# A change to a kernel

A Trainium2 kernel in Tile. Each change is traced through the code before it is run; then its result is given, and at the end why.

## The inputs

From the reference program:

~~~python
D_MODEL = 1024
BATCH = 1
SEQ = 256
DEPTH = 2
N_HEADS = 16
HEAD_DIM = D_MODEL // N_HEADS
D_FF = ((8 * D_MODEL // 3 + 127) // 128) * 128
CONV_WIDTH = 3
CHUNK = 64
Q_BLOCK = 128
N_A_LAYERS = DEPTH // 2
N_B_LAYERS = DEPTH - N_A_LAYERS
RMS_EPS = 1e-6
FORGET_BIAS = 3.0
N_MIXERS = 2
N_ATTN_LAYERS = (DEPTH + 1) // 2
N_REC_LAYERS = DEPTH // 2
HEAD_DIM_2 = 64
N_HEADS_2 = D_MODEL // HEAD_DIM_2
N_KV_HEADS = 2
GROUP = N_HEADS_2 // N_KV_HEADS
ATTN_WIDTH = N_HEADS_2 * HEAD_DIM_2
KV_WIDTH = N_KV_HEADS * HEAD_DIM_2
ATTN_IN = 2 * ATTN_WIDTH + 2 * KV_WIDTH
WINDOW = 128
ATTN_BLOCK = 128
ROPE_THETA = 500000.0
ROPE_DIM = HEAD_DIM_2 // 4
REC_HEADS = 8
REC_KEY_DIM = 128
REC_VALUE_DIM = D_MODEL // REC_HEADS
FORGET_DIM = REC_HEADS * REC_KEY_DIM
REC_WIDTH = REC_HEADS * REC_VALUE_DIM
REC_IN = 2 * FORGET_DIM + 2 * REC_WIDTH
REC_CHUNK = 32
NORM_EPS = 1e-6
_drawn_inputs = setup_inputs
def setup_inputs(seed=0):
    out = dict(first_inputs(seed))
    for name, value in second_inputs(seed + 1).items():
        if name != "x":
            out[name + "_2"] = value
    return out
def setup_inputs(seed=0):
    import zlib
    import numpy as np
    out = dict(_drawn_inputs(seed))
    spreads = {}
    factors = {'pre_norm_w_2': 3.141,
     'post_norm_w_2': 4.831,
     'attn_sinks_2': 5.254,
     'rec_lb_logits_2': 2.802,
     'rec_gnorm_w_2': 27.207,
     'attn_b_out_2': 8.0}
    for name, (base, spread) in spreads.items():
        noise = np.random.default_rng([zlib.crc32(name.encode()), seed]).standard_normal(out[name].shape)
        drawn = base * np.exp(spread * noise) if base else spread * noise
        out[name] = __import__('jax').numpy.asarray(drawn.astype(out[name].dtype))
    for name, factor in factors.items():
        out[name] = (out[name] * factor).astype(out[name].dtype)
    return out
~~~

## The kernel

This version passes the check below. Parts that the changes do not touch are left out, as marked.

~~~python
from contextlib import ExitStack
import numpy as np
import concourse.bass as bass
import concourse.tile as tile
from concourse import mybir
from concourse._compat import with_exitstack
F32 = mybir.dt.float32
F32R = mybir.dt.float32r
BF16 = mybir.dt.bfloat16
U8 = mybir.dt.uint8
I32 = mybir.dt.int32
AF = mybir.ActivationFunctionType
ALU = mybir.AluOpType
AX = mybir.AxisListType
P = 128
T = 256
D = 1024
KC = D // P
H = 16
DH = 64
DFF = 2816
NFF = DFF // P
EPS = 1e-6
NEG = -1.0e30
PCOLS = {}
_off = 0
for _n, _w in (
    ("sb_pre", 8), ("sb_post", 8), ("kv_g", 8), ("fox_pre", 8), ("fox_post", 8),
    ("ffn_pre0", 8), ("ffn_pre1", 8), ("ffn_post0", 8), ("ffn_post1", 8),
    ("pre2_0", 8), ("pre2_1", 8), ("post2_0", 8), ("post2_1", 8), ("b_out", 8),
    ("lg0", 8), ("lg1", 8), ("bq", 8), ("bz", 8), ("bk", 1), ("bv", 1),
    ("gn", 1), ("sinks", 16), ("b_f", 1),
    ("cw0", 4 * 2 * NFF), ("cw1", 4 * 2 * NFF),
):
    PCOLS[_n] = (_off, _w)
    _off += _w
NPAR = _off
LEVELS = (1, 2, 4, 8, 16, 32, 64)
@with_exitstack
def tile_model(
    ctx: ExitStack, tc, x_t, par, pos, cf, cb, cm,
    w_qkv, w_o, w_kv, w_f, w_fq, w_fo, w_up, w_dn, w_ain, w_aout, w_rin, w_rout,
    out, dbg=None,
):
    nc = tc.nc
    V, S, G, PE = nc.vector, nc.scalar, nc.gpsimd, nc.tensor
    const = ctx.enter_context(tc.tile_pool(name="const", bufs=1))
    wraw = ctx.enter_context(tc.tile_pool(name="wraw", bufs=3))
# ... lines 49 to 55 stand in the diff
        return big.tile([P, KC, T], dt, tag="set", name=name, bufs=6)
    def t2(name, shape=(P, 2, T), dt=F32):
        return tmp.tile(list(shape), dt, tag="t2", name=name, bufs=16)
    hx = big.tile([P, KC, T], F32, tag="h", name="hx", bufs=2)
    pt = const.tile([P, NPAR], F32, name="pt")
    cft = const.tile([P, 4 * P + 2], F32, name="cft")
    cbt = const.tile([P, 9 * P + H], BF16, name="cbt")
    cmt = const.tile([P, 8, P], U8, name="cmt")
    rc, rs, rcq, rsq = [const.tile([P, T], F32, name=n) for n in ("rc", "rs", "rcq", "rsq")]
    wfh = const.tile([P, KC, H], F32R, name="wfh")
    wfl = const.tile([P, KC, H], F32R, name="wfl")
    mhalf = const.tile([P, 1], F32, name="mhalf")
    warm = const.tile([P, T], BF16, name="warm")
    NP0 = 160
    def first_loads():
        nc.scalar.dma_start(pt[:, 0:NP0], par[:, 0:NP0])
        raws = feed.start()
        for q in range(4):
            nc.sync.dma_start(hx[:, 2 * q:2 * q + 2], x_t[:, 2 * q:2 * q + 2])
            for i in range(2):
                c = slice(q * 512, q * 512 + 512)
                (nc.scalar if q == 0 and i == 0 else nc.sync).dma_start(raws[i][:, c], srcs[i][:, c])
        V.memset(mhalf, -0.5)
        V.memset(warm, 1.0)
    def more_loads():
        nc.sync.dma_start(cft, cf)
        feed.load()
        nc.sync.dma_start(pt[:, NP0:], par[:, NP0:])
        stage = act_set(F32, "stage").rearrange("p c t -> p (c t)")
        nc.sync.dma_start(stage[:, 0:9 * P + H], cb)
# ... lines 86 to 90 left out
        def casts():
            V.tensor_copy(cbt, stage[:, 0:9 * P + H])
# ... lines 93 to 96 left out
    ident = cft[:, 0:P]
# ... lines 98 to 102 left out
    identb = cbt[:, 0:P]
    m_strict = cbt[:, P:2 * P]
    m_causal = cbt[:, 2 * P:3 * P]
    m_gqa = cbt[:, 3 * P:6 * P]
    m_fox = cbt[:, 6 * P:9 * P]
    sel = cbt[:, 9 * P:9 * P + H]
    def pc(name, i=0, n=1):
        o, w = PCOLS[name]
        return pt[:, o + i:o + i + n]
# ... lines 112 to 118 left out
    def ffn_srcs(layer):
        r, d = [], 0
        for j in range(NFF):
            r.append(w_up[layer, j])
            if j >= 5 and j % 2 == 1:
                r.append(w_dn[layer, d])
# ... lines 125 to 138 left out
    class Feed:
        def __init__(self):
# ... lines 141 to 146 left out
            self.done = set()
            self.late = None
        def load(self):
            while self.loaded < NG and self.loaded < self.split // 2 + NR and self.late is None:
# ... lines 151 to 162 left out
        def quarter(self, q):
            for i in range(2):
                p, c = 2 * i + q // 2, slice(q % 2 * 512, q % 2 * 512 + 512)
                raw = self.raw[i][:, q * 512:q * 512 + 512]
                S.copy(self.hi[p][:, c], raw)
                V.tensor_tensor(self.lo[p][:, c], raw, self.hi[p][:, c].bitcast(F32), op=ALU.subtract)
            self.split = q + 1
        def flush(self):
            if self.late is not None:
# ... lines 172 to 174 left out
        def pump(self, n=1):
            for _ in range(n):
# ... lines 177 to 179 left out
                if i >= NG or (p >= NH and (p - NH) not in self.done):
# ... lines 181 to 185 left out
                S.copy(self.hi[p], raw)
# ... lines 187 to 192 left out
        def need(self, p):
# ... lines 194 to 197 left out
            if self.late is not None and self.late[0] == p:
                self.flush()
    feed = Feed()
    class Gran:
# ... lines 202 to 213 left out
        def end(self, half):
            feed.done.add(2 * self.i + half)
    class Lazy:
        def __init__(self, f):
            self.f, self.v = f, None
        def __call__(self):
            if self.v is None:
                self.v = self.f()
            return self.v
    def mm3(o, wh, wl, ah, al, first, last, tok=False, part=None):
        ps = [(wh, ah), (wl, ah), (wh, al)]
        for i in {None: (0, 1, 2), 0: (0, 1), 1: (2,)}[part]:
            w, x_ = ps[i][::-1] if tok else ps[i]
            PE.matmul(o, w, x_, start=(first and i == 0), stop=(last and i == 2), skip_group_check=True)
    def cols_unit(gr, bk, a, j, k, tok, part=None):
        def f():
            wh, wl = gr.get(k)
            ah, al = a
            c = slice(j * P, (j + 1) * P)
# ... lines 233 to 240 left out
    def cols(a, tok=False, then=None):
        gr, bk = Gran(KC), Lazy(bank)
        us = [cols_unit(gr, bk, a, j, k, tok) for k in range(KC) for j in range(2)]
        if then is not None:
            us.append(lambda: then(bk()))
        return us
    def cols_outer(a, toks):
        gs = [(Gran(KC), Lazy(bank)) for _ in toks]
        per = [[cols_unit(gr, bk, a, j, k, tok, part) for part in range(2)
                for (gr, bk), tok in zip(gs, toks) for j in range(2)] for k in range(KC)]
        return per, [bk for _, bk in gs]
    def rows_unit(gr, acc, kk, c, act, first, last):
        def f():
            wh, wl = gr.get(kk)
            ah, al = act
            cs = slice(c * P, (c + 1) * P)
# ... lines 257 to 268 left out
    def spread(us, fs, step=2):
        step = min(step, len(us) // max(len(fs), 1))
        assert step > 0
        r = []
        for i, u in enumerate(us):
            r.append(u)
            if i % step == step - 1 and i // step < len(fs):
                r.append(fs[i // step])
        return r
    cnt = [0]
    def run(units, slots=(), pool=0):
        n, m, done = len(units), len(slots), 0
        for i, u in enumerate(units):
            while done < m and done * n <= i * m:
                for f in slots[done]:
                    f()
                done += 1
            u()
            cnt[0] += 1
            feed.pool = pool - i
            if cnt[0] % 4 == 0:
                feed.pump()
        feed.pool = 0
        for sl in slots[done:]:
            for f in sl:
                f()
    def pipeline(items, stride, offs, start=lambda i: 0):
        m = len(items) - 1
        slots = [[] for _ in range(start(m) + m * stride + offs[max(len(st) for st in items) - 1] + 1)]
        for i, st in enumerate(items):
            for s, f in enumerate(st):
                slots[start(i) + i * stride + offs[s]].append(f)
        return slots
    def place(slots, n, unit, stages, step=1):
        at = -(-(unit + 1) * len(slots) // n)
# ... lines 304 to 311 left out
    class SumSq:
        def __init__(self):
            self.run, self.tail, self.b = None, [], None
        def add(self, src, bias=0.0, tail=False):
# ... lines 316 to 343 left out
        G.tensor_tensor(r, r, mhalf.to_broadcast([P, n]), op=ALU.pow)
# ... lines 345 to 351 left out
    def enter(chunk, gains, toks, table=None, before=None):
        sets = [(act_set(F32R, "ah"), act_set(F32R, "al")) for _ in gains]
        per, bks = cols_outer(sets[0], toks)
# ... lines 355 to 385 left out
        sl = [[], [lambda: ssq.cols(True)], [inv], [], [rows_mm], [lambda: V.tensor_copy(rstd, box[0])]]
# ... lines 387 to 389 left out
    def leave(h, acc, last_units, g, bias=None, last=False):
# ... lines 391 to 410 left out
        if last:
            rs_ = tmp.tile([P, T], F32, tag="rstd", name="rb", bufs=2)
            S.copy(rs_, rb)
            for E, c, n in ((V, 0, 2), (G, 2, 1), (V, 3, 2), (G, 5, 1), (V, 6, 1), (V, 7, 1)):
                c = slice(c, c + n)
                t = t2("rt", (P, n, T))
                rr = (rs_ if E is G else rb).rearrange("p (o t) -> p o t", o=1).to_broadcast([P, n, T])
                E.tensor_tensor(t, hn[:, c], rr, op=ALU.mult)
                E.tensor_tensor(t, t, h[:, c], op=ALU.add)
                (nc.scalar if E is G else nc.sync).dma_start(out[:, c], t)
            return
        keep_warm(WARM[1])
        def chunk(c):
            t = tmp.tile([P, T], F32, tag="rt", name="rt", bufs=2)
            V.tensor_tensor(t, hn[:, c], rb, op=ALU.mult)
            V.tensor_tensor(hn[:, c], t, h[:, c], op=ALU.add)
            return hn[:, c]
        return hn, chunk
    def bc2(r):
        return r.rearrange("p (o t) -> p o t", o=1).to_broadcast([P, 2, T])
    def split2(src, hi, lo):
        S.copy(hi, src)
        V.tensor_tensor(lo, src, hi.bitcast(F32), op=ALU.subtract)
    def split_stages(src, hi, lo):
        return [lambda: S.copy(hi, src()),
                lambda: V.tensor_tensor(lo, src(), hi.bitcast(F32), op=ALU.subtract)]
    def acc_banks():
        return [bank() for _ in range(4)]
    dbgs = [0]
    def debug(h):
        if dbg is not None:
# ... lines 442 to 447 left out
    def rope_angles():
        ang, n = t2("ang", (P, T)), t2("rn", (P, T))
        def s0():
            V.tensor_copy(ang, rcq.bitcast(I32))
            V.tensor_scalar(ang, ang, invf, None, op0=ALU.mult)
            V.tensor_scalar(n, ang, float(1 / (2 * np.pi)), MAGIC, op0=ALU.mult, op1=ALU.add)
        def s1():
            V.tensor_scalar(n, n, MAGIC, None, op0=ALU.subtract)
            V.scalar_tensor_tensor(rs, n, -TWO_PI_1, ang, op0=ALU.mult, op1=ALU.add)
            V.scalar_tensor_tensor(rs, n, -TWO_PI_2, rs, op0=ALU.mult, op1=ALU.add)
        def s2():
            V.scalar_tensor_tensor(rs, n, -TWO_PI_3, rs, op0=ALU.mult, op1=ALU.add)
# ... lines 460 to 462 left out
        def s4():
            V.tensor_scalar(rc, rc, -1.0, float(np.pi / 2), op0=ALU.mult, op1=ALU.add)
# ... lines 465 to 470 left out
        V.tensor_scalar(rs, rs, rsgn, None, op0=ALU.mult)
        V.tensor_scalar(rcq, rc, 0.125, None, op0=ALU.mult)
        V.tensor_scalar(rsq, rs, 0.125, None, op0=ALU.mult)
# ... lines 474 to 476 left out
    def lower_bounds():
        w = tmp.tile([P, 8, KC], F32, tag="lb", name="lb", bufs=1)
        l0, l1 = pc("lg0", 0, 8), pc("lg1", 0, 8)
# ... lines 480 to 483 left out
        def s1():
            S.activation(w[:, 1:3], w[:, 1:3], AF.Exp)
        def s2():
            V.tensor_tensor(w[:, 3], w[:, 1], w[:, 2], op=ALU.add)
            V.reciprocal(w[:, 3], w[:, 3])
# ... lines 489 to 491 left out
        def s4():
            V.tensor_tensor(w[:, 4], w[:, 1], w[:, 2], op=ALU.add)
            V.tensor_tensor(w[:, 4], w[:, 4], w[:, 1], op=ALU.subtract)
        def s5():
            V.tensor_scalar(w[:, 5], w[:, 4], -1.0, 1.0, op0=ALU.mult, op1=ALU.add)
# ... lines 497 to 503 left out
        def s8():
            for src, dst in ((w[:, 4], lbA), (w[:, 5], lbC)):
                V.tensor_tensor(dst, dst, src, op=ALU.add)
# ... lines 507 to 509 left out
    def pv(heads):
        b = bank((P, T))
        for s in range(2):
            for i, (v, w) in enumerate(heads):
                PE.matmul(b[64 * i:64 * i + 64, s * P:T], v(s), w()[:, s * T:(s + 1) * T - s * P], start=(s == 0),
                          stop=(s == 1), skip_group_check=True)
        return b
    def stick(h, chunk):
        (a,), rstd, rcol, (bq, bk), sl = enter(chunk, ["sb_pre"], [False, False], LOGEXP, feed.quarter)
        oh, ol = act_set(F32R, "oh"), act_set(F32R, "ol")
        Q, K, W, OB, pair = {}, {}, {}, {}, {}
        def ev_q(g, b):
            Q[g] = t2("q")
            V.scalar_tensor_tensor(Q[g], b, 0.125, bc2(rstd), op0=ALU.mult, op1=ALU.mult)
        def ev_k(g, b):
            K[g] = t2("k")
            V.tensor_tensor(K[g], b, bc2(rstd), op=ALU.mult)
        def ev_v(g, b):
            W[g] = t2("v")
            for tt in range(2):
                S.activation(W[g][:, tt], b[:, tt], AF.Copy, scale=rcol()[:, tt:tt + 1])
        n = T + P
        def head(g, c, hh):
            o = 64 * hh
            st = {}
            def z_mm():
                ks, qs = K[g][o:o + 64, c], Q[g][o:o + 64, c]
                z = st["z"] = bank((P, 512))
                PE.matmul(z[:, 0:T], ks[:, 0:P], qs, start=True, stop=False, skip_group_check=True)
                PE.matmul(z[:, T:n], ks[:, P:T], qs[:, P:T], start=False, stop=False, skip_group_check=True)
                PE.matmul(z[:, 0:P], identb, m_strict, start=False, stop=False, skip_group_check=True)
                PE.matmul(z[:, T:n], identb, m_strict, start=False, stop=True, skip_group_check=True)
            def softplus():
                e = st["e"] = t2("e", (P, n))
                S.activation(e, st["z"][:, :n], AF.Abs)
                S.activation(e, e, AF.Exp, scale=-1.0)
                S.activation(e, e, AF.Ln, bias=1.0)
            def softplus2():
                sp = st["sp"] = t2("sp", (P, n))
                V.scalar_tensor_tensor(sp, st["z"][:, :n], 0.0, st["e"], op0=ALU.max, op1=ALU.add)
            def later_mm():
                z, sp = st["z"], st["sp"]
                PE.matmul(z[:, 0:T], negtri, sp[:, 0:T], start=False, stop=False, skip_group_check=True)
                PE.matmul(z[:, P:T], negone, sp[:, T:n], start=False, stop=False, skip_group_check=True)
                PE.matmul(z[:, T:n], negtri, sp[:, T:n], start=False, stop=True, skip_group_check=True)
            def weights():
                at = st["at"] = t2("at", (P, n))
                S.activation(at, st["z"][:, :n], AF.Exp)
            pair.setdefault((g, c), []).append((lambda s: W[g][:, s, c * P + o:c * P + o + 64], lambda: st["at"]))
            def pv_mm():
                OB[g, c] = pv(pair[g, c])
            r = [z_mm, softplus, softplus2, later_mm, weights]
            return r + ([pv_mm] + split_stages(lambda: OB[g, c], oh[:, 2 * g + c], ol[:, 2 * g + c]) if hh else [])
        run(cols(a, True, lambda b: ev_v(0, b)), sl + [[lambda: ev_q(0, bq)], [lambda: ev_k(0, bk)], [casts], []])
        acc = Lazy(acc_banks)
        kcs = [(oh[:, c], ol[:, c]) for c in range(KC)]
        us = []
        for g in range(1, 4):
            us += (cols(a, False, lambda b, g=g: ev_q(g, b)) + cols(a, False, lambda b, g=g: ev_k(g, b))
                   + cols(a, True, lambda b, g=g: ev_v(g, b)))
        for i in range(3):
            us += rows(acc, kcs[2 * i:2 * i + 2], i == 0)
        heads = [head(g, c, hh) for g in range(4) for c in range(2) for hh in range(2)]
        slots = pipeline(heads, 5, (0, 1, 3, 5, 6, 8, 9, 10))
        slots[20].append(later)
        for i, f in enumerate(lower_bounds() + rope_angles()):
            slots[28 + i].append(f)
        slots[-1].append(rope_sines)
        run(us, slots, len(us) - 16)
        return leave(h, acc, rows_last(acc, kcs[6:8]), "sb_post")
    def ffn(h, chunk, layer, side=()):
        (a,), rstd, _, bs, sl = enter(chunk, [f"ffn_pre{layer}"], [False, False], "gelu_apprx_tanh_and_others")
        cw = f"cw{layer}"
        acts = {}
        def conv(b, j):
            u, cv, ge, gu = t2("u"), t2("cv"), t2("ge", (P, T)), t2("gu", (P, T))
# ... lines 586 to 589 left out
            def tap(s, t):
                i = 4 * (2 * j + s)
                n = 2 - t
                V.scalar_tensor_tensor(cv[:, s, n:T], u[:, s, 0:T - n], pc(cw, i + t), cv[:, s, n:T],
                                       op0=ALU.mult, op1=ALU.add)
            def s0():
                V.tensor_tensor(u, b, bc2(rstd), op=ALU.mult)
            def s1():
                for s in range(2):
                    i = 4 * (2 * j + s)
                    S.activation(cv[:, s], u[:, s], AF.Identity, scale=pc(cw, i + 2), bias=pc(cw, i + 3))
# ... lines 601 to 606 left out
                tap(1, 0)
            def s4():
                V.tensor_tensor(gu, ge, cv[:, 1], op=ALU.mult)
            def s5():
                S.copy(hi, gu)
            def s6():
                V.tensor_tensor(lo, gu, hi.bitcast(F32), op=ALU.subtract)
            pend.extend([s0, s1, s2, s3, s4, s5, s6])
        pend = []
        def go(us):
            sl = [[f] for f in pend]
            pend.clear()
            run(us, sl, len(us) if j < NFF - 1 else 0)
        conv(bs[0], 0)
        conv(bs[1], 1)
        first = list(pend)
        pend[:] = [f for x in sl for f in x] + [f for x in zip(first[:7], first[7:]) for f in x]
        acc = Lazy(acc_banks)
        d = 0
        for j in range(2, NFF):
            if j == 12:
                pend.extend(side)
            go(cols(a, False, lambda b: conv(b, j)))
            if j % 2 == 1 and j >= 5:
                go(rows(acc, [acts[2 * d], acts[2 * d + 1]], d == 0))
                d += 1
        while d < NFF // 2 - 1:
# ... lines 634 to 679 stand in the diff
        Q, K, W, OB, pair = {}, {}, {}, {}, {}
        def ev_q(g, b):
            Q[g] = t2("q")
            V.scalar_tensor_tensor(Q[g], b, 0.125, bc2(rstd), op0=ALU.mult, op1=ALU.mult)
        def ev_k(g, b):
            K[g] = t2("k")
            V.tensor_tensor(K[g], b, bc2(rstd), op=ALU.mult)
        def ev_v(g, b):
            W[g] = t2("v")
            for tt in range(2):
                S.activation(W[g][:, tt], b[:, tt], AF.Copy, scale=rcol()[:, tt:tt + 1])
        bf = bank((P, T))
        for k in range(KC):
            mm3(bf[:H], wfh[:, k], wfl[:, k], akv[0][:, k], akv[1][:, k], k == 0, k == KC - 1)
        g3 = tmp.tile([P, T], BF16, tag="g3", name="g3", bufs=1)
        xf, ef, one = t2("xf", (P, T)), t2("ef", (P, T)), t2("one", (P, T))
        def gate0():
            V.tensor_tensor(xf[:H], bf[:H], rstd[:H], op=ALU.mult)
            V.tensor_scalar(xf[:H], xf[:H], pc("b_f")[:H], -1.0, op0=ALU.add, op1=ALU.mult)
            V.memset(one[:H], 1.0)
            V.memset(g3, 0.0)
        def gate1():
            S.activation(ef[:H], xf[:H], AF.Abs)
            S.activation(ef[:H], ef[:H], AF.Exp, scale=-1.0)
            S.activation(ef[:H], ef[:H], AF.Ln, bias=1.0)
        def gate2():
            V.scalar_tensor_tensor(ef[:H], xf[:H], 0.0, ef[:H], op0=ALU.max, op1=ALU.add)
            V.tensor_tensor_scan(xf[:H], one[:H], ef[:H], 0.0, op0=ALU.mult, op1=ALU.add)
        def gate3():
            V.tensor_copy(g3[0:H], xf[:H])
            V.tensor_copy(ef[:H], g3[0:H])
            V.tensor_tensor(xf[:H], xf[:H], ef[:H], op=ALU.subtract)
        def gate4():
            V.tensor_copy(g3[32:32 + H], xf[:H])
# ... lines 714 to 733 stand in the diff
            + split[:2] + [[gate3]] + split[2:4] + [[gate4]] + split[4:], 99)
        run(cols(aq, False, lambda b: ev_q(0, b)), (), 99)
        acc = Lazy(acc_banks)
        kcs = [(oh[:, c], ol[:, c]) for c in range(KC)]
        us = []
        for g in range(1, 4):
            q = cols(aq, False, lambda b, g=g: ev_q(g, b)) if g == 1 else []
            us += q or (cols(akv, False, lambda b, g=g: ev_k(g, b)) + cols(aq, False, lambda b, g=g: ev_q(g, b))
# ... lines 742 to 749 stand in the diff
        e = t2(name)
# ... lines 751 to 765 stand in the diff
            V.tensor_scalar(kv[:, 0], kv[:, 0], pc("bk"), None, op0=ALU.add)
            V.tensor_scalar(kv[:, 1], kv[:, 1], pc("bv"), None, op0=ALU.add)
        def rot_k():
            ksh = t2("ksh", (P, T))
            V.stream_shuffle(ksh, kv[:, 0], SHUF)
            V.tensor_tensor(ksh, ksh, rs, op=ALU.mult)
            V.tensor_tensor(kr, kv[:, 0], rc, op=ALU.mult)
            V.tensor_tensor(kr, kr, ksh, op=ALU.add)
        def tr_v():
            vb = bank((P, 2, P))
            for tt in range(2):
                PE.transpose(vb[:, tt], kv[:, 1, tt * P:(tt + 1) * P], ident)
            V.tensor_copy(vt, vb)
        def ev_z(g, b):
            u = t2("zu")
            f = silu_stages(zs[:, 2 * g:2 * g + 2], u, "ze", G)
            def bias():
                for c in range(2):
                    V.tensor_scalar(u[:, c], u[:, c], pc("bz", 2 * g + c), None, op0=ALU.add)
            silu[g] = [lambda: V.tensor_tensor(u, b, bc2(rstd), op=ALU.mult), bias] + f
        def ev_q(g, b):
            q, qs_ = t2("q"), t2("qsh")
            Q[g] = q
            def bias():
                for c in range(2):
                    V.tensor_scalar(q[:, c], q[:, c], pc("bq", 2 * g + c), None, op0=ALU.add)
            def rot():
                V.tensor_tensor(qs_, qs_, bc2(rsq), op=ALU.mult)
                V.tensor_tensor(q, q, bc2(rcq), op=ALU.mult)
# ... lines 795 to 814 stand in the diff
            return [lambda k=k: silu[g][k]() for k in range(8)]
        ev_q(0, bq)
        run(cols(a, False, lambda b: ev_z(0, b)), sl + [[lambda: ev_kv(bkv)], [rope[0][0]], [rope[0][1]], [rot_k]], 99)
        us, ends = [], []
        for g in range(1, 4):
            us += cols(a, False, lambda b, g=g: ev_q(g, b))
            ends.append((len(us) - 1, q_of(g)))
            us += cols(a, False, lambda b, g=g: ev_z(g, b))
            ends.append((len(us) - 1, z_of(g)))
        acc = Lazy(acc_banks)
# ... lines 825 to 832 stand in the diff
            place(slots, len(us), unit, stages)
        run(us, slots, len(us) - 16)
        return leave(h, acc, rows_last(acc, kcs[6:8]), "post2_0", bias="b_out")
    REC = (6, (1, 5, 10, 13), (3, 6, 9, 13, 16, 18, 20, 22, 24), (24, 82, 138, 192))
    def hgrn(h, chunk):
        sts = []
        for i in range(2):
            st = tmp.tile([P, 2, 3, P], F32, tag=f"st{i}", name=f"st{i}", bufs=1)
            G.memset(st, 0.0)
            sts.append(st)
        (a,), rstd, rcol, (bf, bq), sl = enter(chunk, ["pre2_1"], [False, False])
        oh, ol = act_set(F32R, "oh"), act_set(F32R, "ol")
        F, U, W, ZU, ready = {}, {}, {}, {}, set()
        def ev(d, g, b):
            if g not in d:
                d[g] = t2("ev")
            V.tensor_tensor(d[g], b, bc2(rstd), op=ALU.mult)
        def ev_v(g, b):
            W[g] = t2("v")
            for tt in range(2):
                S.activation(W[g][:, tt], b[:, tt], AF.Copy, scale=rcol()[:, tt:tt + 1])
            ready.add(("v", g))
        states = [act_set(F32, "state") for _ in range(2)]
        def rec(g):
            st = sts[g % 2]
            X = {}
            kk, pp, rr, q = [states[g % 2][:, 2 * i:2 * i + 2] for i in range(4)]
            def gates():
                l, ls = t2("l"), t2("ls")
# ... lines 862 to 864 left out
                def g2():
                    G.memset(rr, 0.0)
                    for c in range(2):
                        i = 2 * g + c
                        S.activation(l[:, c], ls[:, c], AF.Abs, scale=-1.0, bias=lbD[:, i:i + 1])
                        V.tensor_scalar(pp[:, c], ls[:, c], lbC[:, i:i + 1], lbA[:, i:i + 1], op0=ALU.add, op1=ALU.max)
                def g3():
                    for c in range(2):
                        i = 2 * g + c
                        S.activation(kk[:, c], F[g][:, c], AF.Exp, bias=lbC[:, i:i + 1])
                return [lambda: S.activation(l, F[g], AF.Abs), lambda: S.activation(l, l, AF.Exp, scale=-1.0),
                        lambda: S.activation(l, l, AF.Ln, bias=1.0), g1, g2,
                        lambda: S.activation(l, l, AF.Exp, scale=-1.0), lambda: S.activation(l, l, AF.Ln, bias=1.0),
                        g3, lambda: G.tensor_tensor(pp, pp, l, op=ALU.add), lambda: ready.add(("k", g))]
            def query():
                return silu_stages(q, U[g], "qe", G) + [lambda: ready.add(("q", g))]
            def scores(lhs, rhs):
                b = bank((P, 2, 2, P))
                for c in range(2):
                    for tt in range(2):
                        s_ = slice(tt * P, (tt + 1) * P)
                        PE.matmul(b[:, c, tt], lhs[:, c, s_], rhs[:, c, s_], start=(c == 0 and tt == 0), stop=True, skip_group_check=True)
                return b
            def select(b, mask):
                mk = cmt[:, mask].rearrange("p (o t) -> p o t", o=1).to_broadcast([P, 2, P])
                for c in range(2):
                    V.copy_predicated(st[:, c, 0:3:2], mk, b[:, c])
            def diag_mm():
                assert ("k", g) in ready and ("q", g) in ready
                X["b", -1] = scores(kk, q)
# ... lines 895 to 900 left out
            def lev_exp(li):
                def f():
                    m, halves = views(li)
                    ex = X["ex", li] = t2("ex")
                    (p0, p1), (r0, r1), (e0, e1) = halves(pp), halves(rr), halves(ex)
                    S.activation(e1, p1, AF.Exp)
                    if m > 1:
                        S.activation(e0, r0, AF.Exp)
                    if m < P:
                        nb = T // m
                        G.tensor_tensor(r0, r0, p1[:, :, m - 1:m].to_broadcast([P, nb, m]), op=ALU.add)
                        G.tensor_tensor(p1, p1, p0[:, :, m - 1:m].to_broadcast([P, nb, m]), op=ALU.add)
                return f
            def lev_mul(li):
                def f():
                    m, halves = views(li)
                    qk = X["qk", li] = t2("qk")
                    (e0, e1), (y0, y1) = halves(X["ex", li]), halves(qk)
# ... lines 919 to 925 left out
            def lev_mm(li):
                def f():
                    qk = X["qk", li]
                    if li < len(LEVELS):
                        X["b", li] = scores(qk, qk)
                    else:
                        b = X["b", li] = bank((P, 2, P))
                        for c in range(2):
                            PE.matmul(b[:, c], qk[:, c, 0:P], qk[:, c, P:T], start=(c == 0), stop=True, skip_group_check=True)
                return f
            def lev_sel(li):
                def f():
                    if li < len(LEVELS):
                        select(X["b", li], li if li >= 0 else 7)
                    else:
                        S.copy(st[:, :, 1], X["b", li])
                return f
            def out_mm():
                ob = X["ob"] = bank()
                v = W[g]
                assert ("v", g) in ready
                for c in range(2):
                    vs = slice(c * P, (c + 1) * P)
                    PE.matmul(ob[:, c], v[:, 0, vs], st[:, c, 0:2].rearrange("p a t -> p (a t)"), start=(c == 0), stop=False, skip_group_check=True)
                    PE.matmul(ob[:, c, P:T], v[:, 1, vs], st[:, c, 2], start=False, stop=True, skip_group_check=True)
            def out_sq():
                X["sq"] = t2("osq")
                S.activation(X["sq"], X["ob"], AF.Square)
            def out_rms():
                sq = X["sq"]
                b = bank((P, 4, 2))
                for i in range(4):
                    PE.matmul(b[:, i], sq[:, i // 2, (i % 2) * P:(i % 2 + 1) * P], ones_d[:, 0:2], start=(i == 0), stop=True, skip_group_check=True)
                X["rc"] = rms_of(b, 4, float(D // P))
            def out_row():
                X["rb"] = rms_rows(X["rc"])
            def out_row2():
                X["rn"] = t2("orn")
                S.copy(X["rn"].rearrange("p c t -> p (c t)"), X["rb"])
            def out_norm():
                y = X["y"] = t2("y")
                V.scalar_tensor_tensor(y, X["ob"], pc("gn"), X["rn"], op0=ALU.mult, op1=ALU.mult)
            def out_gate():
                assert ("z", g) in ready
                G.tensor_tensor(X["y"], X["y"], ZU[g], op=ALU.mult)
            c = slice(2 * g, 2 * g + 2)
            body = {0: [diag_mm], 3: [lev_sel(-1)]}
            def at(k, f):
                body.setdefault(k, []).append(f)
# ... lines 975 to 979 left out
            for k, f in zip(REC[2], [out_mm, out_sq, out_rms, out_row, out_row2, out_norm, out_gate]
                            + split_stages(lambda: X["y"], oh[:, c], ol[:, c])):
# ... lines 982 to 984 left out
        kcs = [(oh[:, c], ol[:, c]) for c in range(KC)]
        def ev_z(g, b):
            u, ZU[g] = t2("zu"), t2("zs")
            return [lambda: V.tensor_tensor(u, b, bc2(rstd), op=ALU.mult)] + silu_stages(ZU[g], u, "ze", G) + [
                lambda: ready.add(("z", g))]
        recs = [rec(g) for g in range(4)]
        F[0], U[0] = t2("ev"), t2("ev")
        run(cols(a, True, lambda b: ev_v(0, b)), sl + [[lambda: ev(F, 0, bf)], [lambda: ev(U, 0, bq)], []], 99)
        us, late = [], [(0, recs[0][0], 2), (1, recs[0][1], 2)]
        for nm in RIN[3:]:
            k, g = nm[0], int(nm[1])
            if k == "F":
                us += cols(a, False, lambda b, g=g: ev(F, g, b))
                late.append((len(us), recs[g][0], 3))
            elif k == "U":
                us += cols(a, False, lambda b, g=g: ev(U, g, b))
                late.append((len(us), recs[g][1], 3))
            elif k == "V":
                us += cols(a, True, lambda b, g=g: ev_v(g, b))
            else:
                us += cols(a, False, lambda b, g=g: ZU.__setitem__(("u", g), b))
                late.append((len(us), lambda g=g: ev_z(g, ZU["u", g]), 2))
        for i in range(3):
            us += rows(acc, kcs[2 * i:2 * i + 2], i == 0)
        n = len(us)
        slots = [[] for _ in range(n)]
        for g in range(4):
            for k, fs in recs[g][2].items():
                slots[min(REC[3][g] + k, n - 1)] += fs
        def start(at, f, step):
            def go():
                for i, x in enumerate(f()):
                    slots[at + i * step].append(x)
            slots[at].insert(0, go)
        for at, f, step in late:
            start(at, f, step)
        run(us, slots, 16)
# ... lines 1022 to 1033 left out
def _cols(w, order):
    k = w.shape[0] // P
    w = np.concatenate([w[:, s:s + n] for s, n in order], axis=1)
# ... lines 1037 to 1041 left out
def _consts():
# ... lines 1043 to 1052 left out
    cb = np.zeros((P, 9 * P + H), np.float32)
# ... lines 1054 to 1056 left out
    after = np.where(i[None, :] > i[:, None], 0.0, NEG)
    cb[:, 3 * P:6 * P] = np.concatenate([causal, after, causal], 1)
    cb[:, 6 * P:9 * P] = np.concatenate([causal, 0 * causal, causal], 1)
    for h in range(H):
# ... lines 1061 to 1068 left out
def _arrays(x, sb_pre_g, sb_w_qkv, sb_w_o, sb_post_g, kv_norm_g, w_kvf, b_f, fox_pre_g, fox_w_q,
# ... lines 1070 to 1084 left out
    pair = lambda a: a.reshape(2, 8, DH).transpose(1, 0, 2).reshape(-1)
# ... lines 1086 to 1099 left out
    heads = [(b + DH * (8 * s + j), DH) for b in (0, 1280) for j in range(8) for s in range(2)]
# ... lines 1101 to 1119 left out
def kernel(**inputs):
# ... lines 1121 to 1125 left out
    for name, a in host.items():
        arrays[f"in_{name}_dram"] = a
        args.append(nc.dram_tensor(f"in_{name}_dram", a.shape, mybir.dt.from_np(a.dtype), kind="ExternalInput").ap())
    for i, (shape, dtype) in enumerate(_OUTS):
        dt = mybir.dt.from_np(np.dtype(dtype))
        args.append(nc.dram_tensor(f"out_{i}_dram", shape, dt, kind="ExternalOutput").ap())
# ... lines 1132 to 1136 left out
~~~

## The check

Each version is built for the chip and then run in the instruction-level simulator with its race detector on. The run must end, and the outputs must be finite and agree with the reference within bounds. A version can fail by a data race, a semaphore race, a deadlock, NaN or inf, wrong values, a read of memory that it has not written, or a refusal by the build. The simulator fills memory that was never written with NaN and refuses most reads of bytes that still belong to an earlier tile. Tile gives a tile its slot at its first write; tiles of one tag take their slots in the order in which the code first writes them, while other ready work may be reordered; a deadlock over slots is found when the kernel is built.

## Change 1, to the kernel above

~~~diff
--- before.py
+++ after.py
@@ -49,7 +49,7 @@
     wspl = ctx.enter_context(tc.tile_pool(name="wspl", bufs=7))
     big = ctx.enter_context(tc.tile_pool(name="big", bufs=2))
     tmp = ctx.enter_context(tc.tile_pool(name="tmp", bufs=2))
-    psum = ctx.enter_context(tc.tile_pool(name="psum", bufs=8, space=bass.MemoryType.PSUM))
+    psum = ctx.enter_context(tc.tile_pool(name="psum", bufs=6, space=bass.MemoryType.PSUM))
     def bank(shape=(P, 2, T)):
         return psum.tile(list(shape), F32, tag="b", name="bank")
     def act_set(dt, name):
@@ -634,46 +634,56 @@
             go(rows(acc, [acts[2 * d], acts[2 * d + 1]]))
             d += 1
         return leave(h, acc, rows_last(acc, [acts[2 * d], acts[2 * d + 1]]), f"ffn_post{layer}")
-    def soft_pv(zf, sink, vs_of, pair, key, OB, fin):
+    def soft_pair(mask, zf, sinks, vs_of, done):
+        st = {}
+        w = [tmp.tile([P, 2, 2], F32, tag=f"nm{i}", name="nm", bufs=3) if i in (0, 1, 3) or sinks is not None else None
+             for i in range(4)]
         n = T + P
-        st = {}
         def z_mm():
-            st["z"] = bank((P, 512))
-            zf(st["z"])
+            z = st["z"] = psum.tile([P, 2, 512], F32, tag="zz", name="zz", bufs=1)
+            for i in range(2):
+                PE.matmul(z[:, i, 0:n], identb, mask, start=True, stop=False, skip_group_check=True)
+            fs = [zf(i) for i in range(2)]
+            for j in range(len(fs[0])):
+                for i in range(2):
+                    c, x, y = fs[i][j]
+                    PE.matmul(z[:, i, c], x, y, start=False, stop=(j == len(fs[0]) - 1), skip_group_check=True)
         def row_max():
             z = st["z"]
-            w = st["w"] = tmp.tile([P, 8], F32, tag="nm", name="nm", bufs=6)
-            V.reduce_max(w[:, 0:1], z[:, 0:P], axis=AX.X, negate=(sink is None))
-            V.reduce_max(w[:, 1:2], z[:, P:n], axis=AX.X, negate=(sink is None))
-            if sink is not None:
-                V.tensor_scalar(w[:, 0:2], w[:, 0:2], sink, -1.0, op0=ALU.max, op1=ALU.mult)
-        def exps():
-            z, w = st["z"], st["w"]
-            p = st["p"] = t2("p", (P, n))
-            if sink is not None:
-                S.activation(w[:, 4:6], w[:, 0:2], AF.Exp, bias=sink)
-            S.activation(p[:, 0:P], z[:, 0:P], AF.Exp, bias=w[:, 0:1], accum_out=w[:, 2:3])
-            S.activation(p[:, P:n], z[:, P:n], AF.Exp, bias=w[:, 1:2], accum_out=w[:, 3:4])
+            neg = sinks is None
+            V.reduce_max(w[0][:, 0], z[:, :, 0:P], axis=AX.X, negate=neg)
+            V.reduce_max(w[0][:, 1], z[:, :, P:n], axis=AX.X, negate=neg)
+            if not neg:
+                nb = sinks[2].rearrange("p (o h) -> p o h", o=1).to_broadcast([P, 2, 2])
+                V.scalar_tensor_tensor(w[0], w[0], -1.0, nb, op0=ALU.mult, op1=ALU.min)
+        def exps(i):
+            z = st["z"]
+            p = st["p", i] = t2("p", (P, n))
+            if sinks is not None:
+                S.activation(w[2][:, :, i], w[0][:, :, i], AF.Exp, bias=sinks[i])
+            for t, c in enumerate((slice(0, P), slice(P, n))):
+                S.activation(p[:, c], z[:, i, c], AF.Exp, bias=w[0][:, t, i:i + 1], accum_out=w[1][:, t, i:i + 1])
         def norm():
-            p, w = st["p"], st["w"]
-            if sink is not None:
-                V.tensor_tensor(w[:, 2:4], w[:, 2:4], w[:, 4:6], op=ALU.add)
-            V.reciprocal(w[:, 6:8], w[:, 2:4])
-            V.tensor_scalar(p[:, 0:P], p[:, 0:P], w[:, 6:7], None, op0=ALU.mult)
-            V.tensor_scalar(p[:, P:n], p[:, P:n], w[:, 7:8], None, op0=ALU.mult)
-        def tr():
-            p = st["p"]
-            tb = st["tb"] = bank((P, 512))
-            PE.transpose(tb[:, 0:P], p[:, 0:P], ident)
-            PE.transpose(tb[:, P:T], p[:, P:T], ident)
-            PE.transpose(tb[:, T:n], p[:, T:n], ident)
-        def tr2():
-            st["pT"] = t2("pT", (P, n))
-            S.copy(st["pT"], st["tb"][:, :n])
-        pair.setdefault(key, []).append((vs_of, lambda: st["pT"]))
+            if sinks is not None:
+                V.tensor_tensor(w[1], w[1], w[2], op=ALU.add)
+            V.reciprocal(w[3], w[1])
+            for i in range(2):
+                p = st["p", i]
+                V.tensor_scalar(p[:, 0:P], p[:, 0:P], w[3][:, 0, i:i + 1], None, op0=ALU.mult)
+                V.tensor_scalar(p[:, P:], p[:, P:], w[3][:, 1, i:i + 1], None, op0=ALU.mult)
+        def tr(i):
+            p = st["p", i]
+            tb = st["tb", i] = bank((P, 3, P))
+            for j in range(3):
+                PE.transpose(tb[:, j], p[:, j * P:(j + 1) * P], ident)
+        def tr2(i):
+            st["pT", i] = t2("pT", (P, T + P))
+            S.copy(st["pT", i].rearrange("p (j t) -> p j t", j=3), st["tb", i])
         def pv_mm():
-            OB[key] = pv(pair[key])
-        return [z_mm, row_max, exps, norm, tr, tr2] + ([pv_mm] + fin if fin else [])
+            done(pv([(lambda s, i=i: vs_of(i, s), lambda i=i: st["pT", i]) for i in range(2)]))
+        return [z_mm, row_max, lambda: exps(0), lambda: exps(1), norm,
+                lambda: tr(0), lambda: tr2(0), lambda: tr(1), lambda: tr2(1), pv_mm]
+    FOX = (10, (0, 2, 4, 5, 7, 9, 10, 11, 12, 14, 15, 16))
     def fox(h, chunk):
         (akv, aq), rstd, rcol, (bk, bv), sl = enter(chunk, ["kv_g", "fox_pre"], [False, True], LOGEXP)
         oh, ol = act_set(F32R, "oh"), act_set(F32R, "ol")
@@ -714,20 +724,17 @@
             V.tensor_copy(ef[:H], g3[32:32 + H])
             V.tensor_tensor(xf[:H], xf[:H], ef[:H], op=ALU.subtract)
             V.tensor_copy(g3[64:64 + H], xf[:H])
-        n = T + P
-        def head(g, c, hh):
-            o = 64 * hh
-            hd = 4 * g + 2 * c + hh
-            def zf(z):
+        def heads(g, c):
+            def zf(i):
+                o, hd = 64 * i, 4 * g + 2 * c + i
                 ks, qs = K[g][o:o + 64, c], Q[g][o:o + 64, c]
                 sl = sel[0:96, hd:hd + 1].to_broadcast([96, P])
-                PE.matmul(z[:, 0:n], identb, m_fox, start=True, stop=False, skip_group_check=True)
-                PE.matmul(z[:, 0:P], sl, g3[0:96, 0:P], start=False, stop=False, skip_group_check=True)
-                PE.matmul(z[:, P:n], sl, g3[0:96, :], start=False, stop=False, skip_group_check=True)
-                PE.matmul(z[:, 0:P], qs[:, 0:P], ks[:, 0:P], start=False, stop=False, skip_group_check=True)
-                PE.matmul(z[:, P:n], qs[:, P:T], ks, start=False, stop=True, skip_group_check=True)
-            fin = split_stages(lambda: OB[g, c], oh[:, 2 * g + c], ol[:, 2 * g + c]) if hh else []
-            return soft_pv(zf, None, lambda s: W[g][:, s, c * P + o:c * P + o + 64], pair, (g, c), OB, fin)
+                c0, c1 = slice(0, P), slice(P, T + P)
+                return [(c0, sl, g3[0:96, 0:P]), (c1, sl, g3[0:96, :]), (c0, qs[:, 0:P], ks[:, 0:P]), (c1, qs[:, P:T], ks)]
+            def vs_of(i, s_):
+                return W[g][:, s_, c * P + 64 * i:c * P + 64 * i + 64]
+            return soft_pair(m_fox, zf, None, vs_of, lambda b: OB.__setitem__((g, c), b)) + split_stages(
+                lambda: OB[g, c], oh[:, 2 * g + c], ol[:, 2 * g + c])
         norm, split = sl[:6], sl[6:]
         run(cols(akv, False, lambda b: ev_k(1, b)) + cols(akv, True, lambda b: ev_v(1, b)),
             norm + [[gate0], [lambda: ev_k(0, bk)], [gate1], [lambda: ev_v(0, bv)], [gate2]]
@@ -742,8 +749,7 @@
                         + cols(akv, True, lambda b, g=g: ev_v(g, b)))
         for i in range(3):
             us += rows(acc, kcs[2 * i:2 * i + 2], i == 0)
-        heads = [head(g, c, hh) for g in range(4) for c in range(2) for hh in range(2)]
-        run(us, pipeline(heads, 5, (0, 1, 2, 3, 5, 6, 8, 9, 10)), len(us) - 16)
+        run(us, pipeline([heads(g, c) for g in range(4) for c in range(2)], *FOX), len(us) - 16)
         return leave(h, acc, rows_last(acc, kcs[6:8]), "fox_post")
     SHUF = [((i + 8) % 16 if i < 16 else i) for i in range(32)]
     def silu_stages(dst, u, name, last=V):
@@ -751,15 +757,17 @@
         return [lambda: S.activation(e, u, AF.Abs), lambda: S.activation(e, e, AF.Exp, scale=-1.0),
                 lambda: S.activation(e, e, AF.Ln, bias=1.0), lambda: V.scalar_tensor_tensor(e, u, 0.0, e, op0=ALU.min, op1=ALU.subtract),
                 lambda: S.activation(e, e, AF.Exp), lambda: last.tensor_tensor(dst, u, e, op=ALU.mult)]
-    GQ = (5, (0, 2, 4, 6, 9, 10, 12, 13, 14, 15), 8)
+    GQ = (9, (0, 2, 4, 5, 7, 9, 10, 11, 12, 14, 15, 16, 17), 8)
     def gqa(h, chunk):
         (a,), rstd, _, (bkv, bq), sl = enter(chunk, ["pre2_0"], [False, False], LOGEXP)
         zs = act_set(F32, "zs")
         oh, ol = act_set(F32R, "oh"), act_set(F32R, "ol")
         kv = tmp.tile([P, 2, T], F32, tag="st0", name="kv", bufs=1)
         krv = tmp.tile([P, 2, T], F32, tag="st1", name="krv", bufs=1)
+        nsink = tmp.tile([P, H], F32, tag="nsink", name="nsink", bufs=1)
+        V.tensor_scalar(nsink.rearrange("p (j i) -> p i j", i=2), pc("sinks", 0, H).rearrange("p (i j) -> p i j", i=2), -1.0, None, op0=ALU.mult)
         kr, vt = krv[:, 0], krv[:, 1].rearrange("p (a b) -> p a b", a=2)
-        Q, OB, rope, silu, ready, pair = {}, {}, {}, {}, set(), {}
+        Q, OB, rope, silu, ready = {}, {}, {}, {}, set()
         n = T + P
         def ev_kv(b):
             V.tensor_tensor(kv, b, bc2(rstd), op=ALU.mult)
@@ -795,20 +803,19 @@
             rope[g] = [lambda: V.tensor_tensor(q, b, bc2(rstd), op=ALU.mult), bias,
                        lambda: V.stream_shuffle(qs_, q, SHUF), rot,
                        lambda: V.tensor_tensor(q, q, qs_, op=ALU.add), lambda: ready.add(g)]
-        def head(g, c, kvh):
-            o, j = 64 * kvh, 2 * g + c
-            def zf(z):
+        def heads(g, c):
+            j = 2 * g + c
+            y = {}
+            def zf(i):
                 assert g in ready
-                q = Q[g]
-                PE.matmul(z[:, 0:n], identb, m_gqa, start=True, stop=False, skip_group_check=True)
-                PE.matmul(z[:, 0:P], q[o:o + 64, c, 0:P], kr[o:o + 64, 0:P], start=False, stop=False, skip_group_check=True)
-                PE.matmul(z[:, P:n], q[o:o + 64, c, P:T], kr[o:o + 64, :], start=False, stop=True, skip_group_check=True)
-            y = {}
+                q, o = Q[g], 64 * i
+                return [(slice(0, P), q[o:o + 64, c, 0:P], kr[o:o + 64, 0:P]), (slice(P, T + P), q[o:o + 64, c, P:T], kr[o:o + 64, :])]
             def gated():
                 y[0] = t2("y", (P, T))
                 V.tensor_tensor(y[0], OB[j], zs[:, j], op=ALU.mult)
-            fin = [gated] + split_stages(lambda: y[0], oh[:, j], ol[:, j]) if kvh else []
-            return soft_pv(zf, pc("sinks", 8 * kvh + j), lambda s: vt[:, s, o:o + 64], pair, j, OB, fin)
+            sinks = [pc("sinks", 8 * i + j) for i in range(2)] + [nsink[:, 2 * j:2 * j + 2]]
+            return soft_pair(m_gqa, zf, sinks, lambda i, s_: vt[:, s_, 64 * i:64 * i + 64], lambda b: OB.__setitem__(j, b)) + [
+                gated] + split_stages(lambda: y[0], oh[:, j], ol[:, j])
         def q_of(g):
             return [lambda k=k: rope[g][k]() for k in range(6)]
         def z_of(g):
@@ -825,8 +832,7 @@
         kcs = [(oh[:, c], ol[:, c]) for c in range(KC)]
         for i in range(3):
             us += rows(acc, kcs[2 * i:2 * i + 2], i == 0)
-        heads = [head(g, c, kvh) for g in range(4) for c in range(2) for kvh in range(2)]
-        slots = pipeline(heads, GQ[0], GQ[1], lambda i: GQ[2])
+        slots = pipeline([heads(g, c) for g in range(4) for c in range(2)], GQ[0], GQ[1], lambda i: GQ[2])
         place(slots, len(us), 0, [tr_v] + q_of(0)[2:])
         place(slots, len(us), 1, z_of(0))
         for unit, stages in ends:
~~~

### Trace

1. Hunks in order.
 - PSUM pool: tag "b" goes from 8 to 6 slots.
 - `soft_pv` becomes `soft_pair`: one tile `zz` of [P,2,512] (bufs=1), tags `nm0`..`nm3` (bufs=3), tag "t2" for `p` and `pT`, tag "b" for `tb` and the `pv` bank.
 - `FOX` is a new schedule tuple, and fox `heads(g, c)` replaces `head`.
 - The fox run line now pipelines 8 pairs.
 - `GQ` changes, and the new tile `nsink` is written in gqa.
 - gqa `heads` replaces `head`, and its pipeline line changes.

2. PSUM space. Tag "b" holds 6 × 2 KiB. `zz` is 2 × 512 × 4 = 4096 bytes, two banks. The sum is 16 KiB, exactly the eight banks of the Trainium skill's PSUM page. No other PSUM tag can be hidden, since the earlier version gave all eight banks to "b". Each half `z[:, i]` is 512 fp32, one whole bank, so no matmul output crosses a bank.

3. Do six slots starve `stick`, which still takes `z` from "b"? `acc` takes 4 once the rows units begin at unit 9 × 17 = 153. Head i holds z over slots 5i to 5i+6, and an odd head holds OB over 5i+8 to 5i+10.
 - At 5i+5 two z tiles live, and z_i ends at 5i+6.
 - At 5i+8 z_{i+1} and OB live.
 - At 5i+10 OB's last read (`V.tensor_tensor(lo, ...)`) and the z_mm of head i+2 share a slot. `pipeline` appends items in order, so the read of head i comes first.
 So at most 2 + 4 = 6. It fits with nothing spare, in code order, and that is the order in which tiles get slots.

4. Other users of "b".
 - ffn: acc 4, the current cols bank, and the earlier one, which `s0` reads in slot 0 before the next first unit. At most 6.
 - fox start: bk, bv, bf, one cols bank, then a norm bank or a row bank; `inv` stands between them. About 5.
 - hgrn: within one rec a score bank lives from 10 to 13 with step 6 if the tuple `REC` is read that way, so one at a time; before acc it is joined by ob, a row bank, a cols bank and a `u` bank. The last rec with acc has ob plus one, or one score bank.
 The lines of `keep_warm`, `rms_rows` and part of `leave` and `rec` are left out, so these counts are partly unseen. Nothing printed exceeds six.

5. fox schedule. `soft_pair` returns 10 stages plus 2 split stages, 12 in all, against 12 offsets in `FOX`. Length is 70 + 16 + 1 = 87 slots. Units are 17 + 2 × 51 + 48 = 167.
 - Pair 0: z_mm at slot 0, exps at 4 and 5, norm 7, tr/tr2 9 to 12, pv 14, split 15 and 16.
 - Pair 1's z_mm is at 10. The last reader of `zz` is exps(1) at slot 5, so the single slot is free.
 - g=2 starts at slot 40, unit 77. K2 ends at unit 34 and Q2 at 51, both earlier; W2 ends near 68, before pv at slot 54.
 - g=3 starts at slot 60, unit 116. Q3 ends at 102; W3 ends at 118, before pv at slot 74, unit 143.
 - Rows for kcs 4,5 begin at unit 151. Pair 5 ends at slot 66, unit 127.
 Every operand is written before it is read. Beside acc only one tb or pv bank lives.

6. gqa schedule: 10 + gated + 2 = 13 stages, 13 offsets. Length is 8 + 63 + 17 + 1 = 89; units 102 + 48 = 150.
 - `assert g in ready`: from `at`, q_of(1) takes slots 11–16 against a start at 26; q_of(2) 31–36 against 44; q_of(3) 51–56 against 62; g=0 takes 1–5 against 8.
 - z_of(3) takes 61–68; gated for pair 6 is at 62 + 15 = 77.
 - Rows for kcs 4,5 at unit 134; pair 5 ends at slot 70, unit 118.
 - `zz`: stride 9 against a last read at 5.
 The remainder of `place` is left out; these slots stay inside 89. At unit 102 the z3 bank is still live, with acc and one tb or pv bank: six at most.

7. Row tiles in `z_mm`. Matmuls for i=0 use partitions 0–63 and for i=1 use 64–127, alternating. Can two row tiles write one bank together, which the Trainium skill names a collision? The destination is `z[:, i, c]`: bank 0 takes only row tile 0 and bank 1 only row tile 64. The preceding mask and gate matmuls span both halves or 96 rows, and occupy shared rows with what follows. The accumulation bits: one `start=True` per bank over all 384 columns and 128 partitions, then adds; the clear in bank 1 does not touch bank 0, as the zero region is one bank.

8. Arithmetic in `row_max`. `w[0]` is [P, t, i]; `w[0][:, 0]` is [P,2] and takes the max over the innermost axis of `z[:, :, 0:P]`, [P,2,128]. One tensor input from PSUM, allowed. Without sinks it is negated. With sinks, `(w * -1) min nb` gives min(-m, -sink) = -max(m, sink), the old value. `nb` broadcasts over t and keeps i.

9. `nsink`: output viewed as "p (j i) -> p i j", input "p (i j) -> p i j", so nsink[2j+i] = -sinks[8i+j]. Slice `2 * j:2 * j + 2` matches `pc("sinks", 8 * i + j)`. It is written at gqa's head, before any row_max. The sinks columns 147–162 straddle NP0=160, and both loads are issued long before.

10. `exps` and `norm`. `w[2]` gets exp(-m + sink) over both t for column i; i=0 and 1 fill all four entries before norm adds them. `w[1]` is filled by four `accum_out` columns, t × i. `w[3]` is the reciprocal; all entries written. In fox `w[2]` is None and every use is behind `sinks is not None`. The eight pairs create `nm` tiles up front, though each gets its slot at first write, and only one pair uses them at a time.

11. `tr`/`tr2`/`pv`. `tb` [P,3,P] is 1536 bytes. Blocks are (q0,k0), (q1,k0), (q1,k1). `pv` reads 0:256 for s=0 and 256:384 for s=1, which fits. The lambdas bind i by default. In `pv` the two heads write partitions 0–63 and 64–127, separate quadrants, so each start clears only its own. `p` and `pT` add four "t2" tiles to about six of Q, K, W: below 16.

12. SBUF growth: twelve small nm slots for six, plus 64 bytes. The total cannot be formed.

13. Weighing: no fault was found. The riskiest access is the z bank of head i+2 in `stick` beside acc with six slots; the item order in `pipeline` closes it. Left over is a small chance of a slot deadlock through unprinted bank users. The forecast is that the version should pass.

Verdict before the run: it passes the check (chance of passing: 83 in 100).

### Result

The version passed the check.

## Why change 1 passed

A near version failed with a data race:

~~~text
PsumBankConflict: PSUM bank conflict (core 0): PE WRITE(bank_4558) and the earlier PE WRITE(bank_4558) both use PSUM bank 3, partitions 0-31, and nothing orders them: the earlier instruction is PE instruction #2937 and engine PE is only synchronized with PE instructions through #2928. PSUM collision: two Tensor Engine matmuls from different row tiles (stationary operands at SBUF partitions 0 and 64, tiling mode 64x128) write the same PSUM bank quadrant (partitions 0-127 and 0-127) without ordering. The PE array runs different row tiles of one tiling mode concurrently; on trn2 this is NRT error 1004 (PSUM_COLLISION) at 4 or more fp32 columns per matmul and silently wrong sums at 1-2 columns.
[cut]
~~~

From that version to this one (the hunks that bear on the fault; 3 others are left out):

~~~diff
--- before.py
+++ after.py
@@ -635,29 +635,33 @@
             d += 1
         return leave(h, acc, rows_last(acc, [acts[2 * d], acts[2 * d + 1]]), f"ffn_post{layer}")
-    def soft_pair(zm, zf, sinks, vs_of, done):
+    def soft_pair(mask, zf, sinks, vs_of, done):
         st = {}
-        w = [tmp.tile([P, 2, 2], F32, tag=f"nm{i}", name="nm", bufs=3) for i in range(5)]
-        def bc(x):
-            return x.rearrange("p (o h) -> p o h", o=1).to_broadcast([P, 2, 2])
-        def z_mm(i):
-            if i == 0:
-                st["z"] = bank(), bank()
-                zm(st["z"][0][:, 0].rearrange("p (h t) -> p h t", h=2), st["z"][1])
-            z0, z1 = st["z"]
-            zf(i, z0[:, 0].rearrange("p (h t) -> p h t", h=2)[:, i], z1[:, i])
+        w = [tmp.tile([P, 2, 2], F32, tag=f"nm{i}", name="nm", bufs=3) if i in (0, 1, 3) or sinks is not None else None
+             for i in range(4)]
+        n = T + P
+        def z_mm():
+            z = st["z"] = psum.tile([P, 2, 512], F32, tag="zz", name="zz", bufs=1)
+            for i in range(2):
+                PE.matmul(z[:, i, 0:n], identb, mask, start=True, stop=False, skip_group_check=True)
+            fs = [zf(i) for i in range(2)]
+            for j in range(len(fs[0])):
+                for i in range(2):
+                    c, x, y = fs[i][j]
+                    PE.matmul(z[:, i, c], x, y, start=False, stop=(j == len(fs[0]) - 1), skip_group_check=True)
         def row_max():
-            z0, z1 = st["z"]
+            z = st["z"]
             neg = sinks is None
-            V.reduce_max(w[0][:, 0], z0[:, 0].rearrange("p (h t) -> p h t", h=2), axis=AX.X, negate=neg)
-            V.reduce_max(w[0][:, 1], z1, axis=AX.X, negate=neg)
+            V.reduce_max(w[0][:, 0], z[:, :, 0:P], axis=AX.X, negate=neg)
+            V.reduce_max(w[0][:, 1], z[:, :, P:n], axis=AX.X, negate=neg)
             if not neg:
-                V.scalar_tensor_tensor(w[0], w[0], -1.0, bc(sinks[2]), op0=ALU.mult, op1=ALU.min)
+                nb = sinks[2].rearrange("p (o h) -> p o h", o=1).to_broadcast([P, 2, 2])
+                V.scalar_tensor_tensor(w[0], w[0], -1.0, nb, op0=ALU.mult, op1=ALU.min)
         def exps(i):
-            z0, z1 = st["z"]
-            p = st["p", i] = t2("p", (P, T + P))
+            z = st["z"]
+            p = st["p", i] = t2("p", (P, n))
             if sinks is not None:
                 S.activation(w[2][:, :, i], w[0][:, :, i], AF.Exp, bias=sinks[i])
-            S.activation(p[:, 0:P], z0[:, 0, i * P:(i + 1) * P], AF.Exp, bias=w[0][:, 0, i:i + 1], accum_out=w[1][:, 0, i:i + 1])
-            S.activation(p[:, P:], z1[:, i], AF.Exp, bias=w[0][:, 1, i:i + 1], accum_out=w[1][:, 1, i:i + 1])
+            for t, c in enumerate((slice(0, P), slice(P, n))):
+                S.activation(p[:, c], z[:, i, c], AF.Exp, bias=w[0][:, t, i:i + 1], accum_out=w[1][:, t, i:i + 1])
         def norm():
             if sinks is not None:
@@ -722,20 +726,13 @@
             V.tensor_copy(g3[64:64 + H], xf[:H])
         def heads(g, c):
-            def zm(z0, z1):
-                m0 = m_fox[:, 0:P].rearrange("p (o t) -> p o t", o=1).to_broadcast([P, 2, P])
-                m1 = m_fox[:, P:].rearrange("p (o t) -> p o t", o=1).to_broadcast([P, 2, T])
-                PE.matmul(z0, identb, m0, start=True, stop=False, skip_group_check=True)
-                PE.matmul(z1, identb, m1, start=True, stop=False, skip_group_check=True)
-            def zf(i, z0, z1):
+            def zf(i):
                 o, hd = 64 * i, 4 * g + 2 * c + i
                 ks, qs = K[g][o:o + 64, c], Q[g][o:o + 64, c]
                 sl = sel[0:96, hd:hd + 1].to_broadcast([96, P])
-                PE.matmul(z0, sl, g3[0:96, 0:P], start=False, stop=False, skip_group_check=True)
-                PE.matmul(z1, sl, g3[0:96, :], start=False, stop=False, skip_group_check=True)
-                PE.matmul(z0, qs[:, 0:P], ks[:, 0:P], start=False, stop=True, skip_group_check=True)
-                PE.matmul(z1, qs[:, P:T], ks, start=False, stop=True, skip_group_check=True)
+                c0, c1 = slice(0, P), slice(P, T + P)
+                return [(c0, sl, g3[0:96, 0:P]), (c1, sl, g3[0:96, :]), (c0, qs[:, 0:P], ks[:, 0:P]), (c1, qs[:, P:T], ks)]
             def vs_of(i, s_):
                 return W[g][:, s_, c * P + 64 * i:c * P + 64 * i + 64]
-            return soft_pair(zm, zf, None, vs_of, lambda b: OB.__setitem__((g, c), b)) + split_stages(
+            return soft_pair(m_fox, zf, None, vs_of, lambda b: OB.__setitem__((g, c), b)) + split_stages(
                 lambda: OB[g, c], oh[:, 2 * g + c], ol[:, 2 * g + c])
         norm, split = sl[:6], sl[6:]
@@ -810,19 +807,13 @@
             j = 2 * g + c
             y = {}
-            def zm(z0, z1):
-                m0 = m_gqa[:, 0:P].rearrange("p (o t) -> p o t", o=1).to_broadcast([P, 2, P])
-                m1 = m_gqa[:, P:].rearrange("p (o t) -> p o t", o=1).to_broadcast([P, 2, T])
-                PE.matmul(z0, identb, m0, start=True, stop=False, skip_group_check=True)
-                PE.matmul(z1, identb, m1, start=True, stop=False, skip_group_check=True)
-            def zf(i, z0, z1):
+            def zf(i):
                 assert g in ready
                 q, o = Q[g], 64 * i
-                PE.matmul(z0, q[o:o + 64, c, 0:P], kr[o:o + 64, 0:P], start=False, stop=True, skip_group_check=True)
-                PE.matmul(z1, q[o:o + 64, c, P:T], kr[o:o + 64, :], start=False, stop=True, skip_group_check=True)
+                return [(slice(0, P), q[o:o + 64, c, 0:P], kr[o:o + 64, 0:P]), (slice(P, T + P), q[o:o + 64, c, P:T], kr[o:o + 64, :])]
             def gated():
                 y[0] = t2("y", (P, T))
                 V.tensor_tensor(y[0], OB[j], zs[:, j], op=ALU.mult)
             sinks = [pc("sinks", 8 * i + j) for i in range(2)] + [nsink[:, 2 * j:2 * j + 2]]
-            return soft_pair(zm, zf, sinks, lambda i, s_: vt[:, s_, 64 * i:64 * i + 64], lambda b: OB.__setitem__(j, b)) + [
+            return soft_pair(m_gqa, zf, sinks, lambda i, s_: vt[:, s_, 64 * i:64 * i + 64], lambda b: OB.__setitem__(j, b)) + [
                 gated] + split_stages(lambda: y[0], oh[:, j], ol[:, j])
         def q_of(g):
~~~

The rule, stated by the message and by the Trainium skill's PSUM page: two matmuls from different row tiles of one tiling mode must not write one bank and quadrant unordered.

The two heads of a pair contract over 64 partitions each, starting at 0 and at 64. The near version grouped by query block. `z0[:, 0]...[:, i]` put both heads' first-block scores in one bank, and `z1[:, i]` put both second-block scores in another. So row tiles 0 and 64 met in both banks. The message reports exactly that: stationary operands at partitions 0 and 64, mode 64x128, bank 3. It does not name the mixer.

This version groups by head. `z = st["z"] = psum.tile([P, 2, 512], F32, tag="zz", ...)` spans two banks, and `PE.matmul(z[:, i, c], x, y, ...)` sends each head's 64-row products to its own bank. The two row tiles may then run concurrently, as the alternating loop invites. The mask and gate matmuls use 128 or 96 rows.

The two banks for `zz` are paid for by `bufs=6`, and a build that finished shows the other users of tag "b" fit.

The trace in hindsight. Step 7 decided it: it asked whether two row tiles could share a bank and closed that with `z[:, i, c]`, the very lines in which the near version differs. Step 13 instead ranked the six-slot fit in `stick` as riskiest. The pass settles that doubt. It also shows that the bank users of step 4 fit in six slots, though not that its counts, which depended on left-out lines or on a guessed reading of `REC`, are exact. Steps 3, 5 and 6 also relied on unprinted parts of `rows_unit`, `rows` and `place`. The figures 153, 87 and 89 follow from the printed code; 167 and 150 also need 16 units for each call of `rows`, whose body is not printed. Step 9's load order and step 11's "about six" were not fully printed either. That the new bank layout is clean on a chip is not run.

To carry over. When matmuls with 64-row operands at partitions 0 and 64 are regrouped into shared PSUM tiles, list for each bank which row tiles write it, and check that two row tiles of one tiling mode never write one bank and quadrant without an order between them.
